# A change to a kernel

A Trainium2 kernel in Tile. Each change is traced through the code before it is run; then its result is given, and at the end why.

## The inputs

From the reference program:

~~~python
D_MODEL = 1024
BATCH = 1
SEQ = 1024
DEPTH = 2
N_A_LAYERS = (DEPTH + 1) // 2
N_B_LAYERS = DEPTH - N_A_LAYERS
HEAD_DIM = 64
N_HEADS = D_MODEL // HEAD_DIM
N_KV = 4
GQA_R = N_HEADS // N_KV
KV_DIM = N_KV * HEAD_DIM
NUM_BUCKETS = 32
MAX_DISTANCE = 2048
CMP_BLOCK = 32
CMP_STRIDE = 16
CMP_HIDDEN = 256
SEL_BLOCK = 64
SEL_TOPN = 8
SEL_Q_CHUNK = 16
FORCE_BONUS = 100.0
WIN = 256
BAND_BLOCK = 128
DILATIONS = ((128, 1), (512, 4), (2048, 16))
N_DIL = len(DILATIONS)
FFN_HIDDEN = -(-8 * D_MODEL // (3 * 256)) * 256
RMS_EPS = 1e-6
NEG_INF = -1e30
A_IN_DIM = D_MODEL + 6 * KV_DIM + 3 * N_HEADS
B_Q_DIM = N_DIL * D_MODEL
SHARED_KV_DIM = N_DIL * 2 * KV_DIM
kernel_name = "yoco_nsa_dilated_hybrid"
_drawn_inputs = setup_inputs
def setup_inputs(seed: int = 0) -> dict:
    key = jax.random.key(seed)
    ks = jax.random.split(key, 20)
    f32 = jnp.float32
    nrm = lambda k, shape, s: s * jax.random.normal(k, shape, f32)
    w = lambda k, shape, fan_in: jax.random.normal(k, shape, f32) * fan_in ** -0.5
    gain = lambda k, shape: 1.0 + 0.05 * jax.random.normal(k, shape, f32)
    cmp_in = CMP_BLOCK * HEAD_DIM
    return {
        "x": jax.random.normal(ks[0], (BATCH, SEQ, D_MODEL), f32),
        "rel_bias": nrm(ks[1], (NUM_BUCKETS, N_HEADS), 0.5),
        "norm_mix": gain(ks[2], (DEPTH, D_MODEL)),
        "norm_ffn": gain(ks[3], (DEPTH, D_MODEL)),
        "a_w_in": w(ks[4], (N_A_LAYERS, D_MODEL, A_IN_DIM), D_MODEL),
        "a_b_gate": nrm(ks[5], (N_A_LAYERS, 3 * N_HEADS), 0.1),
        "a_pe_k": nrm(ks[6], (N_A_LAYERS, CMP_BLOCK, HEAD_DIM), 0.1),
        "a_w1_k": w(ks[7], (N_A_LAYERS, cmp_in, CMP_HIDDEN), cmp_in),
        "a_w2_k": w(ks[8], (N_A_LAYERS, CMP_HIDDEN, HEAD_DIM), CMP_HIDDEN),
        "a_pe_v": nrm(ks[9], (N_A_LAYERS, CMP_BLOCK, HEAD_DIM), 0.1),
        "a_w1_v": w(ks[10], (N_A_LAYERS, cmp_in, CMP_HIDDEN), cmp_in),
        "a_w2_v": w(ks[11], (N_A_LAYERS, CMP_HIDDEN, HEAD_DIM), CMP_HIDDEN),
        "a_w_out": w(ks[12], (N_A_LAYERS, D_MODEL, D_MODEL), D_MODEL),
        "kv_norm": gain(ks[13], (D_MODEL,)),
        "kv_w": w(ks[14], (D_MODEL, SHARED_KV_DIM), D_MODEL),
        "b_w_q": w(ks[15], (N_B_LAYERS, D_MODEL, B_Q_DIM), D_MODEL),
        "b_w_out": w(ks[16], (N_B_LAYERS, D_MODEL, D_MODEL), D_MODEL),
        "ffn_w_up": w(ks[17], (DEPTH, D_MODEL, 2 * FFN_HIDDEN), D_MODEL),
        "ffn_w_down": w(ks[18], (DEPTH, FFN_HIDDEN, D_MODEL), FFN_HIDDEN),
        "final_norm": gain(ks[19], (D_MODEL,)),
    }
def setup_inputs(seed=0):
    import zlib
    import numpy as np
    out = dict(_drawn_inputs(seed))
    spreads = {}
    factors = {'norm_mix': 3.182, 'a_b_gate': 5.109, 'a_pe_k': 8.0, 'kv_norm': 5.706}
    for name, (base, spread) in spreads.items():
        noise = np.random.default_rng([zlib.crc32(name.encode()), seed]).standard_normal(out[name].shape)
        drawn = base * np.exp(spread * noise) if base else spread * noise
        out[name] = __import__('jax').numpy.asarray(drawn.astype(out[name].dtype))
    for name, factor in factors.items():
        out[name] = (out[name] * factor).astype(out[name].dtype)
    return out
~~~

## The kernel

This version passes the check below. Parts that the changes do not touch are left out, as marked.

~~~python
import math
from contextlib import ExitStack
import numpy as np
import concourse.bass as bass
import concourse.tile as tile
from concourse import mybir
from concourse._compat import with_exitstack
F32 = mybir.dt.float32
F32R = mybir.dt.float32r
BF = mybir.dt.bfloat16
AF = mybir.ActivationFunctionType
OP = mybir.AluOpType
AX = mybir.AxisListType
PS = bass.MemoryType.PSUM
DR = bass.MemoryType.DRAM
S = 1024
D = 1024
NT = S // 128
KC = D // 128
H = 16
G = 4
DH = 64
FH = 2816
NJ = FH // 128
BIG = 1e30
NS, NP = 3, 3
LA, L1, L2 = 1151, 511, 255
WA, W1, W2 = 1152, 512, 256
# ... lines 29 to 44 left out
    d1 = 255 - np.arange(L1)
# ... lines 46 to 65 left out
    def __init__(self, tag, shape, dtype, where):
        self.tag, self.shape, self.dtype = tag, shape, dtype
        self.slots = [p for p, n in where for _ in range(n)]
        self.i = 0
    def tile(self):
        k = self.i % len(self.slots)
        self.i += 1
        return self.slots[k].tile(self.shape, self.dtype, name=f"{self.tag}{k}", bufs=1)
@with_exitstack
def trunk(ctx, tc, I, out, dbg=None):
    nc = tc.nc
    def pool(c, name, side="left", space=None):
        if space is not None:
            return c.enter_context(tc.tile_pool(name=name, bufs=1, space=space,
                                                **({} if space is DR else {"reuse_waits": "tile"})))
        return c.enter_context(tc.tile_pool(name=name, bufs=1, side=side, reuse_waits="tile"))
    f32 = lambda ap: ap.bitcast(F32)
    x_in = I["x"].rearrange("b s d -> (b s) d")
    out_v = out.rearrange("b s d -> (b s) d")
    dram = pool(ctx, "dram", space=DR)
    cst = pool(ctx, "cst")
    def dump(name, ap):
        if dbg is not None and name in dbg:
            nc.sync.dma_start(dbg[name], ap)
    ident = cst.tile([128, 128], F32, name="ident")
    nc.sync.dma_start(ident, I["ident"])
    eps = cst.tile([128, 1], F32, name="eps")
    nc.vector.memset(eps, 1e-6)
    def gain(name, ap):
        t = cst.tile([128, KC], F32, name=name)
        nc.gpsimd.dma_start(t, ap.rearrange("(k p) -> p k", p=128))
        return t
    g_mix = [gain(f"gmix{i}", I["norm_mix"][i]) for i in range(2)]
    g_ffn = [gain(f"gffn{i}", I["norm_ffn"][i]) for i in range(2)]
    g_kv = gain("gkv", I["kv_norm"])
    def split(H_, L_, src, scale=None):
        if scale is None:
            nc.scalar.activation(H_, src, AF.Copy)
            nc.vector.tensor_sub(L_, src, f32(H_))
        else:
            nc.scalar.activation(H_, src, AF.Copy, scale=scale)
            nc.vector.scalar_tensor_tensor(L_, src, scale, f32(H_), op0=OP.mult, op1=OP.subtract)
    class Weights:
        def __init__(self, where):
            self.rings = [Ring(t, [128, 1024], d, [(p, n[j]) for p, n in where])
                          for j, (t, d) in enumerate((("wraw", F32), ("wh", F32R), ("wl", F32R)))]
        def load(self, src, a, n, gains=None):
            raw, wh, wl = (r.tile() for r in self.rings)
            v = lambda t: t[:, :a * n].rearrange("p (a n) -> p a n", n=n)
            self.last = nc.sync.dma_start(v(raw), src.rearrange("(a p) n -> p a n", p=128))
            if gains is not None:
                nc.gpsimd.tensor_mul(v(raw), v(raw), gains.unsqueeze(2).to_broadcast([128, a, n]))
            split(wh[:, :a * n], wl[:, :a * n], raw[:, :a * n])
# ... lines 119 to 129 stand in the diff
        ss = p.tile([128, 1], F32, name="nss", bufs=4)
        nc.scalar.activation(junk, xt, AF.Square, accum_out=ss)
        rs = p.tile([128, 1], F32, name="nrs", bufs=4)
        nc.scalar.activation(rs, ss, AF.Sqrt, bias=eps, scale=1.0 / D)
        nc.vector.reciprocal(rs, rs)
        return rs
    def norm_to_hT(p, psp, xget, gains, hH, hL):
        for hf in range(2):
            xs = []
            for t in range(4 * hf, 4 * hf + 4):
                xt = xget(t)
                xn = p.tile([128, D], F32, name="nxn", bufs=4)
                rs = row_scale(p, xt, xn)
                nc.vector.tensor_scalar(xn, xt, rs, None, op0=OP.mult)
                xs.append(xn)
            for k in range(KC):
                pt = mmtile(psp)
                for i in range(4):
                    nc.tensor.transpose(pt[:, i * 128:(i + 1) * 128], xs[i][:, k * 128:(k + 1) * 128], ident)
                split(hH[k][:, hf * 512:(hf + 1) * 512], hL[k][:, hf * 512:(hf + 1) * 512], pt,
                      None if gains is None else gains[:, k:k + 1])
    def alloc_hT(p):
        return ([p.tile([128, S], F32R, name=f"hH{k}") for k in range(KC)],
                [p.tile([128, S], F32R, name=f"hL{k}") for k in range(KC)])
    def proj_T(psp, w, hT, evac):
        (wh, wl), (hH, hL) = w, hT
        for hf in range(2):
            ps = mmtile(psp)
            tk = slice(hf * 512, (hf + 1) * 512)
            for k in range(KC):
                mm3(ps, (wh[:, k], wl[:, k]), (hH[k][:, tk], hL[k][:, tk]), k == 0, k == KC - 1)
            evac(ps, hf)
    def tok_proj(psp, ws, n, hT, tokens, evac):
        hH, hL = hT
        for t in range(NT):
            ps = mmtile(psp)
            tk = tokens(t)
            for k in range(KC):
                mm3(ps[:, :n], (hH[k][:, tk], hL[k][:, tk]), ws[k], k == 0, k == KC - 1)
            evac(t, ps)
    def wide(weights, src, n, na, gains=None):
        ws, k = [], 0
# ... lines 172 to 178 left out
    natural = lambda t: slice(t * 128, (t + 1) * 128)
    NL = LA + L1 + L2
    sA = dram.tile([H, 128 * (WA + 1)], F32, name="sA")
    sR = dram.tile([H, NL], F32, name="sR")
    s1 = dram.tile([H, 128 * (W1 + 2)], F32, name="s1")
    s2 = dram.tile([H, 128 * (W2 + 1)], F32, name="s2")
# ... lines 185 to 192 left out
        for lo in range(0, NL, 512):
# ... lines 194 to 200 left out
    def bias_skewed(t, lo, n, pitch, h, prev):
        a, r = t[:], sR[:]
        dst = bass.AP(tensor=a.tensor, offset=a.offset + h * a.ap[0][0], ap=[[a.ap[0][0], 4], [pitch, 128], [1, n]])
        src = bass.AP(tensor=r.tensor, offset=r.offset + h * NL + lo, ap=[[NL, 4], [0, 128], [1, n]])
        with after(prev):
            nc.sync.dma_start(dst, src)
# ... lines 207 to 210 left out
        ps = psp.tile([128, 512], F32, name="pt", bufs=NP)
# ... lines 212 to 218 left out
    def evac_o(p, po, dst):
        ov = po[:].rearrange("p (c e q) -> p c e q", e=2, q=128)
        tmp = p.tile([128, 2, 128], F32, name="ot", bufs=2)
        for e in range(2):
            own, oth = slice(64 * e, 64 * e + 64), slice(64 - 64 * e, 128 - 64 * e)
            nc.scalar.activation(tmp[own], ov[oth, :, e, :], AF.Copy)
            nc.vector.tensor_add(dst[own], ov[own, :, e, :], tmp[own])
    def pipelined(jobs, lag=1):
        waiting = []
        for j in jobs:
            waiting.append(j())
            if len(waiting) > lag:
                waiting.pop(0)()
        for b in waiting:
            b()
    def store_heads(dst, t, cols):
        for b in range(2):
            for z in range(2):
                nc.gpsimd.dma_start(dst(b, z)[:, cols], f32(t[z][b * 64:(b + 1) * 64]))
    qS = dram.tile([H, 128, S], F32, name="qS")
    kS = dram.tile([2, G, 2, DH, S], F32, name="kS")
# ... lines 240 to 246 stand in the diff
    vc = ares.tile([128, G, 128], F32R, name="vc")
    hctx = ExitStack()
    hT = alloc_hT(pool(hctx, "hTa", "right"))
    ppctx = ExitStack()
    psp = pool(ppctx, "pp", space=PS)
    with ExitStack() as c:
        wts = Weights([(pool(c, "pw", "right"), (3, 5, 5))])
        with ExitStack() as c2:
            np_ = pool(c2, "pn")
            def xget(t):
                xt = np_.tile([128, D], F32, name="nx", bufs=3)
                nc.sync.dma_start(xt, x_in[t * 128:(t + 1) * 128])
                return xt
            norm_to_hT(np_, psp, xget, g_mix[0], *hT)
        cctx = ExitStack()
        cp = pool(cctx, "pc")
        st = pool(c, "pst", "right")
        def evac_c(kc2, ch):
            def f(ps, hf):
                for b in range(2):
                    g = 2 * ch + b
                    src = ps[b * 64:(b + 1) * 64]
# ... lines 269 to 274 left out
        def blocks_proj(i):
            kc2 = cp.tile([128, G, S + 16], F32, name="kc2")
            nc.gpsimd.memset(kc2[:, :, S - 1:], 0.0)
            for ch in range(2):
                c0 = 1024 + 256 * i + 128 * ch
# ... lines 280 to 309 left out
                hl = cp.tile([128, 2, 256], F32R, name="hl")
# ... lines 311 to 325 left out
            def f(t, ps):
                vt = st.tile([128, G, 128], F32R, name="vt", bufs=2)
                split(vt[:, :, 0:64], vt[:, :, 64:128], ps[:, :256].rearrange("p (g d) -> p g d", d=64))
                nc.gpsimd.dma_start(vS[i, t], f32(vt))
                if i == 1:
                    nc.vector.tensor_copy(gates[:, t, :], ps[:, 256:304])
# ... lines 332 to 335 left out
        steps = compress(0, kc2, wts)
# ... lines 337 to 345 left out
        for _ in steps:
# ... lines 347 to 349 left out
            def f(ps, hf):
                t = [st.tile([128, 512], F32R, name=n, bufs=2) for n in ("sth", "stl")]
                split(*t, ps)
                store_heads(lambda b, z: kS[i, 2 * ch + b, z], t, slice(hf * 512, (hf + 1) * 512))
            return f
        def evac_q(ch):
            def f(ps, hf):
                t = [st.tile([128, 512], F32R, name=n, bufs=2) for n in ("sth", "stl")]
                split(*t, ps, -DH ** -0.5)
                store_heads(lambda b, z: qS[2 * ch + b, z * 64:(z + 1) * 64], t, slice(hf * 512, (hf + 1) * 512))
# ... lines 360 to 365 left out
        steps = compress(1, kc2, wts)
# ... lines 367 to 371 left out
        for _ in steps:
# ... lines 373 to 378 left out
        for ch in range(2, 8):
# ... lines 380 to 382 left out
    oT = pool(oT_ctx, "oTa", "right").tile([128, KC, S], F32, name="oT")
    with ExitStack() as c:
        kB = pool(c, "aB")
        wk = pool(c, "aw")
        psp = pool(c, "ap", space=PS)
# ... lines 388 to 403 left out
        def load_group(g):
            Q, T, TW = [], [], []
            K = [[rK.tile() for _ in range(2)] for _ in range(2)]
# ... lines 407 to 435 left out
        def cmp_job(g, t):
            Q, T, TW, C, K, V = grp[g]
# ... lines 438 to 478 left out
                s2_ = wk.tile([128, 16], F32, name="s2", bufs=2)
# ... lines 480 to 482 left out
                mt = psp.tile([128, 512], F32, name="pt", bufs=NP)
# ... lines 484 to 487 left out
            dg = wk.tile([128, 4], F32, name="dg", bufs=3)
# ... lines 489 to 496 left out
        def dense_job(g, t, br, hp):
            Q, T, TW, C, K, V = grp[g]
# ... lines 499 to 526 left out
            for e in range(2):
                nc.scalar.activation(P[:, e, :n], P[:, e, :n], AF.Exp, bias=mm[:, e:e + 1], scale=-1.0,
                                     accum_out=sm[:, e:e + 1])
# ... lines 530 to 533 left out
            def back():
                po = po_[g, t]
                for b0 in range(0, nb, 2):
                    bs = range(b0, min(b0 + 2, nb))
                    th, tl = transposed(wk, psp, [P[:, e, b * 128:(b + 1) * 128] for b in bs for e in range(2)], 128)
                    for i, b in enumerate(bs):
                        last = br == 1 and b == nb - 1
                        cs = slice(i * 256, (i + 1) * 256)
                        o_ = po[:, hp * 256:(hp + 1) * 256]
                        v_ = V[br - 1][:, k0 + b, :]
                        nc.tensor.matmul(o_, v_, th[:, cs], start=False, stop=False, skip_group_check=True)
                        nc.tensor.matmul(o_, v_, tl[:, cs], start=False, stop=last, skip_group_check=True)
                if br == 1 and hp == 1:
                    evac_o(wk, po, oT[:, 2 * g:2 * g + 2, tok(t)])
            return back
        def jobs():
            load_group(0)
            yield lambda: cmp_job(*units[0])
            for i, u in enumerate(units):
                if u[1] == 1 and u[0] + 1 < G:
                    load_group(u[0] + 1)
                yield lambda: dense_job(*u, 2, 0)
                if i + 1 < len(units):
                    yield lambda: cmp_job(*units[i + 1])
                yield lambda: dense_job(*u, 2, 1)
                yield lambda: dense_job(*u, 1, 0)
# ... lines 560 to 686 stand in the diff
        psp = pool(c, "bp", space=PS)
        crows = [bB.tile([128, S], F32R, name=f"crow{i}") for i in range(2)]
        rs_f = wk.tile([128, 4, 128], F32, name="rows", bufs=1)
        nc.sync.dma_start(rs_f, I["rowsel"])
        rowsel = bB.tile([128, 4, 128], F32R, name="rowsel")
        nc.vector.tensor_copy(rowsel, rs_f)
        for crow in crows:
            for a in range(2):
                nc.scalar.activation(crow[:, a * 512:(a + 1) * 512], rs_f, AF.Copy, scale=0.0)
        rQ = [Ring(f"Q{i}", [128, S], F32R, [(bB if i == 0 else bA, 4)]) for i in range(3)]
        rK = [Ring(f"K{i}", [128, S], F32R, [(bB if i == 0 else bA, 2)]) for i in range(3)]
        rV = [Ring(f"V{i}", [128, NT, 128], F32R, [(bB if i == 0 else bA, 1)]) for i in range(3)]
        rT0 = Ring("T0", [128, 256], F32, [(bB, 5)])
        rT12 = Ring("T12", [128, 384], F32, [(bA, 4), (bB, 4)])
        grp = {}
        def load(i, g):
            Q = [rQ[i].tile() for _ in range(4)]
            K = [rK[i].tile() for _ in range(2)]
            V = rV[i].tile()
# ... lines 706 to 712 left out
        def load_T12(g, e):
            T = []
# ... lines 715 to 720 left out
        def load_T0(g):
            T = []
# ... lines 723 to 731 left out
            P = wk.tile([128, 2, 384], F32, name="P", bufs=4)
# ... lines 733 to 793 left out
                px = psp.tile([128, 512], F32, name="pt", bufs=NP)
# ... lines 795 to 799 left out
            px = psp.tile([128, 512], F32, name="pt", bufs=NP)
# ... lines 801 to 805 left out
            cc = wk.tile([128, NT, 8], F32, name="cc", bufs=2)
# ... lines 807 to 820 left out
                px = psp.tile([128, 512], F32, name="pt", bufs=NP)
# ... lines 822 to 830 left out
                        px = psp.tile([128, 512], F32, name="pt", bufs=NP)
# ... lines 832 to 835 left out
        def jobs():
# ... lines 837 to 842 left out
            for g in range(G):
                grp["st", g] = (wk.tile([128, NT, 8], F32, name="st12", bufs=2),
                                wk.tile([128, NT, 8], F32, name="st0", bufs=2),
                                wk.tile([128, 2, S], F32, name="o12", bufs=2))
                for r in range(8):
# ... lines 848 to 851 left out
                    if r == 1:
                        load(0, g)
                        load_T0(g)
                merges[g] = merge(g)
                for t in range(NT):
                    for hp in range(2):
                        yield lambda: near_job(g, t, hp)
                    if t in (2, 4):
                        next(merges[g])
                    if t == 1 and g + 1 < G:
                        loads12(g + 1)
        merges = {}
        pipelined(jobs())
        for _ in merges[G - 1]:
# ... lines 866 to 882 stand in the diff
def kernel(**inputs):
    import concourse.bacc as bacc
    from concourse.bass_utils import run_bass_kernel_spmd
    nc = bacc.Bacc("TRN2", target_bir_lowering=False, num_devices=1)
    arrays, aps = {}, {}
    consts = shape_constants()
    for name in _INS + list(consts):
        a = np.ascontiguousarray(inputs[name] if name in _INS else consts[name])
        arrays[f"in_{name}_dram"] = a
        aps[name] = nc.dram_tensor(f"in_{name}_dram", a.shape, mybir.dt.from_np(a.dtype), kind="ExternalInput").ap()
    o = nc.dram_tensor("out_0_dram", (1, S, D), F32, kind="ExternalOutput").ap()
# ... lines 894 to 897 left out
~~~

## The check

Each version is built for the chip and then run in the instruction-level simulator with its race detector on. The run must end, and the outputs must be finite and agree with the reference within bounds. A version can fail by a data race, a semaphore race, a deadlock, NaN or inf, wrong values, a read of memory that it has not written, or a refusal by the build. The simulator fills memory that was never written with NaN and refuses most reads of bytes that still belong to an earlier tile. Tile gives a tile its slot at its first write; tiles of one tag take their slots in the order in which the code first writes them, while other ready work may be reordered; a deadlock over slots is found when the kernel is built.

## Change 1, to the kernel above

~~~diff
--- before.py
+++ after.py
@@ -119,11 +119,11 @@
             return v(wh), v(wl)
     def after(prev):
         return tc.issue_after(prev.ins) if prev is not None else ExitStack()
-    def mm3(ps, lhs, rhs, first, last):
+    def mm3(ps, lhs, rhs, first, last, shared=False):
         (lh, ll), (rh, rl) = lhs, rhs
-        nc.tensor.matmul(ps, lh, rh, start=first, stop=False)
-        nc.tensor.matmul(ps, lh, rl, start=False, stop=False)
-        nc.tensor.matmul(ps, ll, rh, start=False, stop=last)
+        nc.tensor.matmul(ps, lh, rh, start=first, stop=False, skip_group_check=bool(shared))
+        nc.tensor.matmul(ps, lh, rl, start=False, stop=False, skip_group_check=bool(shared))
+        nc.tensor.matmul(ps, ll, rh, start=False, stop=last, skip_group_check=bool(shared))
     def mmtile(psp):
         return psp.tile([128, 512], F32, name="mm", bufs=4)
     def row_scale(p, xt, junk):
@@ -240,7 +240,7 @@
     vS = dram.tile([2, NT, 128, G, 128], F32, name="vS")
     W = I["a_w_in"][0]
     actx, oT_ctx, kctx = ExitStack(), ExitStack(), ExitStack()
-    ares = pool(actx, "ares", "right")
+    ares = pool(actx, "ares")
     gates = ares.tile([128, NT, 48], F32, name="gates")
     kcH = ares.tile([128, G, DH], F32R, name="kcH")
     kcL = ares.tile([128, G, DH], F32R, name="kcL")
@@ -560,127 +560,498 @@
                 yield lambda: dense_job(*u, 1, 1)
         pipelined(jobs())
     kctx.close()
+    actx.close()
     dump("oT", oT)
-    def out_proj(weights, psp, hT, xr, w):
-        hH, hL = hT
-        for hf in range(2):
-            for k in range(KC):
-                tk = slice(hf * 512, (hf + 1) * 512)
-                split(hH[k][:, tk], hL[k][:, tk], oT[:, k, tk])
-        for hf in range(2):
-            ws = wide(weights, w[:, hf * 512:(hf + 1) * 512], 512, 2)
-            def evac(t, ps):
-                xs = xr[:, t, hf * 512:(hf + 1) * 512]
-                nc.vector.tensor_add(xs, xs, ps)
-            tok_proj(psp, ws, 512, hT, natural, evac)
-    def ffn(p, weights, psp, hT, xr, layer):
+    class Pairs:
+        def __init__(self, p, n):
+            self.p, self.n = p, n
+        def __call__(self, src, eng=None):
+            h, l = [self.p.tile([128, 512], F32R, name=n_, bufs=self.n) for n_ in ("ph", "pl")]
+            nc.scalar.activation(h, src, AF.Copy)
+            (eng or nc.vector).tensor_sub(l, src, f32(h))
+            return h, l
+    class Turns:
+        def __init__(self, parts):
+            self.parts, self.i = parts, 0
+        def __call__(self):
+            self.i += 1
+            return self.parts[(self.i - 1) % len(self.parts)]
+    def part(t, i):
+        return t[0][:, i * 128:(i + 1) * 128], t[1][:, i * 128:(i + 1) * 128]
+    def staged(steps):
+        run = None
+        for prep in steps:
+            nxt = prep()
+            if run is not None:
+                run()
+            run = nxt
+        run()
+    def bank_of(ps, name):
+        return ps.tile([128, 512], F32, name=name, bufs=1)
+    def rows_steps(ps, spare, pairs, tmp, blocks, xr):
+        X, tA, tB = [], [], []
+        n = len(blocks)
+        def step(ops, onX, where, sums=None, whole=False):
+            def operands(i):
+                if sums is not None:
+                    sums(i, *blocks[i])
+                return pairs(ops[0](i)), pairs(ops[1](i))
+            def prep():
+                ready = [operands(0)]
+                def run():
+                    if whole:
+                        ready.extend(operands(i) for i in range(1, n))
+                        order = [(i, t) for t in range(4) for i in range(n)]
+                    else:
+                        order = [(i, t) for i in range(n) for t in range(4)]
+                    banks = X if onX else [bank_of(ps, spare[t % len(spare)]) for t in range(4)]
+                    if onX == 1:
+                        X.extend(bank_of(ps, f"dx{t}") for t in range(4))
+                    for i, t in order:
+                        if i == len(ready):
+                            ready.append(operands(i))
+                        a, b = ready[i]
+                        mm3(banks[t], part(a, t), b, i == 0 and onX != 2, i == n - 1, onX)
+                        if i == n - 1:
+                            for r, c in where:
+                                xs = xr[:, 4 * r + t, c * 512:(c + 1) * 512]
+                                nc.vector.tensor_add(xs, xs, banks[t])
+                return run
+            return prep
+        def sums1(i, a, b):
+            (a11, a21, a12, a22), (b11, b12, b21, b22) = a, b
+            tA.append(tmp("a", i))
+            tB.append(tmp("b", i))
+            nc.gpsimd.tensor_add(tA[i], a21, a22)
+            nc.gpsimd.tensor_sub(tB[i], b12, b11)
+            nc.gpsimd.tensor_sub(a21, a11, a21)
+            nc.gpsimd.tensor_sub(b12, b22, b12)
+        def sums2(i, a, b):
+            (a11, a21, a12, a22), (b11, b12, b21, b22) = a, b
+            nc.gpsimd.tensor_sub(tA[i], tA[i], a11)
+            nc.gpsimd.tensor_sub(tB[i], b22, tB[i])
+            nc.gpsimd.tensor_sub(a12, a12, tA[i])
+            nc.gpsimd.tensor_sub(b21, b21, tB[i])
+        A = lambda j: lambda i: blocks[i][0][j]
+        B = lambda j: lambda i: blocks[i][1][j]
+        T = lambda i: tA[i], lambda i: tB[i]
+        return [step((A(0), B(0)), 1, [(0, 0)]),
+                step((A(2), B(2)), 0, [(0, 0)]),
+                step(T, 0, [(1, 1), (0, 1)], sums1),
+                step(T, 2, [(0, 1)], sums2),
+                step((A(2), B(3)), 0, [(0, 1)]),
+                step((A(1), B(1)), 2, [(1, 1)]),
+                step((A(3), B(2)), 2, [(1, 0)], whole=True)]
+    class Blocks:
+        def __init__(self):
+            self.ops = {}
+        def add(self, p, names):
+            for n in names:
+                self.ops[n] = [tuple(p.tile([128, 512], F32R, name=f"{n}{z}{i}") for z in "hl") for i in range(4)]
+        def split_own(self, name, i, src):
+            h, l = self.ops[name][i]
+            nc.scalar.activation(h, src, AF.Copy)
+            nc.vector.tensor_sub(l, src, f32(h))
+        def scaled(self, tmp, xt, dg):
+            ss = cst.tile([128, 2], F32, name="nss2", bufs=4)
+            for h in range(2):
+                xh, junk = xt[:, h * 512:(h + 1) * 512], tmp("junk")
+                if h == 0:
+                    nc.scalar.activation(junk, xh, AF.Square, accum_out=ss[:, 0:1])
+                else:
+                    nc.vector.tensor_tensor_reduce(out=junk, in0=xh, in1=xh, scale=1.0, scalar=0.0, op0=OP.mult,
+                                                   op1=OP.add, accum_out=ss[:, 1:2])
+            nc.vector.tensor_add(ss[:, 0:1], ss[:, 0:1], ss[:, 1:2])
+            nc.scalar.activation(ss[:, 0:1], ss[:, 0:1], AF.Sqrt, bias=eps, scale=1.0 / D)
+            nc.vector.reciprocal(ss[:, 0:1], ss[:, 0:1])
+            nc.vector.tensor_scalar(dg, ident, ss[:, 0:1], None, op0=OP.mult)
+        def half(self, tmp, ps, banks, xr, gains, hf, raws=None):
+            gain = lambda k: 1.0 if gains is None else gains[:, k:k + 1]
+            banks = Turns(banks)
+            if hf == 1:
+                self.b12, self.b22, self.s = raws[0:4], raws[4:8], raws[8:12]
+            def prep():
+                dgs = tmp("dg")
+                dg = [dgs[:, j * 128:(j + 1) * 128] for j in range(4)]
+                for j in range(4):
+                    self.scaled(tmp, xr[:, 4 * hf + j, :], dg[j])
+                def run():
+                    for i in range(4):
+                        for k in (i, i + 4):
+                            pt = bank_of(ps, banks())
+                            for j in range(4):
+                                nc.tensor.matmul(pt[:, j * 128:(j + 1) * 128],
+                                                 xr[:, 4 * hf + j, k * 128:(k + 1) * 128], dg[j],
+                                                 start=True, stop=True)
+                            if hf == 0:
+                                h, l = self.ops["B11" if k < 4 else "B21"][i]
+                                split(h, l, pt, None if gains is None else gain(k))
+                            else:
+                                nc.scalar.activation((self.b12, self.b22)[k // 4][i], pt, AF.Copy, scale=gain(k))
+                                if k < 4:
+                                    nc.vector.scalar_tensor_tensor(self.s[i], pt, gain(k), f32(self.ops["B11"][i][0]),
+                                                                   op0=OP.mult, op1=OP.subtract)
+                    if hf == 1:
+                        self.sums("T1")
+                return run
+            return prep
+        def sums(self, name):
+            V, P = nc.vector, nc.gpsimd
+            for i in range(4):
+                e = P if i % 2 else V
+                b12, b22, s_ = self.b12[i], self.b22[i], self.s[i]
+                src = s_
+                if name == "T1":
+                    e.tensor_sub(s_, s_, f32(self.ops["B11"][i][1]))
+                elif name == "T2":
+                    e.tensor_sub(s_, b22, s_)
+                elif name == "T3":
+                    e.tensor_sub(b12, b22, b12)
+                    src = b12
+                elif name == "T4":
+                    h, l = self.ops["B21"][i]
+                    e.tensor_sub(s_, f32(h), s_)
+                    e.tensor_add(s_, s_, f32(l))
+                else:
+                    src = b22
+                self.split_own(name, i, src)
+        def first_steps(self, steps, norm):
+            def with_sums(step, name):
+                def prep():
+                    run = step()
+                    self.sums(name)
+                    return run
+                return prep
+            need = dict(m6="T2", m7="T3", m4="T4", m3="B22")
+            out = [f if n not in need else with_sums(f, need[n]) for n, f in steps]
+            return out[:2] + [norm] + out[2:]
+    def cols_steps(ps, banks, order, pairs, tmp, ops, load, done, view=lambda x: x):
+        st = {}
+        nx, ny1, ny2 = banks
+        bank = lambda n, name: st.setdefault(n, bank_of(ps, name)) if n not in st else st[n]
+        def blk(b, a, name, first):
+            for i in range(4):
+                mm3(b, part(a, i), ops[name][i], first and i == 0, i == 3, True)
+        def m1():
+            st["W"] = load()
+            a = pairs(st["W"][0])
+            def run():
+                blk(bank("x", nx), a, "B11", True)
+                st["d0"] = tmp("d0")
+                nc.scalar.activation(st["d0"], view(st["x"][:]), AF.Copy)
+            return run
+        def m2():
+            a = pairs(st["W"][1])
+            def run():
+                y = bank_of(ps, ny1)
+                blk(y, a, "B21", True)
+                nc.vector.tensor_add(st["d0"], st["d0"], view(y[:]))
+                done(0, 0, st["d0"])
+            return run
+        def s1():
+            if "s1" not in st:
+                a11, a12, a21, a22 = st["W"]
+                st["s1"] = tmp("s1")
+                nc.gpsimd.tensor_add(st["s1"], a21, a22)
+                nc.gpsimd.tensor_sub(a21, a11, a21)
+            return st["s1"]
+        def m5():
+            a = pairs(s1())
+            def run():
+                blk(bank("y", ny2), a, "T1", True)
+            return run
+        def m6():
+            a11, a12, a21, a22 = st["W"]
+            s = s1()
+            s2 = tmp("s2") or s
+            nc.gpsimd.tensor_sub(s2, s, a11)
+            a = pairs(s2)
+            nc.gpsimd.tensor_sub(a12, a12, s2)
+            def run():
+                blk(bank("x", nx), a, "T2", False)
+                st["d1"] = tmp("d1")
+                nc.scalar.activation(st["d1"], view(st["x"][:]), AF.Copy)
+            return run
+        def m7():
+            a = pairs(st["W"][2])
+            def run():
+                blk(bank("x", nx), a, "T3", False)
+                st["c"] = tmp("c")
+                nc.scalar.activation(st["c"], view(st["x"][:]), AF.Copy)
+                nc.vector.tensor_add(st["c"], st["c"], view(st["y"][:]))
+            return run
+        def m4():
+            a = pairs(st["W"][3])
+            def run():
+                blk(bank("x", nx), a, "T4", False)
+                done(1, 0, st["x"])
+            return run
+        def m3():
+            a = pairs(st["W"][1])
+            def run():
+                blk(bank("y", ny2), a, "B22", False)
+                nc.vector.tensor_add(st["d1"], st["d1"], view(st["y"][:]))
+                done(0, 1, st["d1"])
+                done(1, 1, st["c"])
+            return run
+        fs = dict(m1=m1, m2=m2, m3=m3, m4=m4, m5=m5, m6=m6, m7=m7)
+        return [(n, fs[n]) for n in order.split()]
+    def out_proj(p, ps, xr, oT, w, norm):
+        raw = [p.tile([128, 1024], F32, name=f"ow{k}") for k in range(KC)]
+        for i in range(4):
+            for k in (i, i + 4):
+                nc.sync.dma_start(raw[k], w[k * 128:(k + 1) * 128, :])
+        lo, hi = slice(0, 512), slice(512, 1024)
+        blocks = [((oT[:, i, lo], oT[:, i, hi], oT[:, i + 4, lo], oT[:, i + 4, hi]),
+                   (raw[i][:, lo], raw[i][:, hi], raw[i + 4][:, lo], raw[i + 4][:, hi])) for i in range(4)]
+        steps = rows_steps(ps, ("dr0", "dr1", "ux", "uy"), Pairs(p, 6),
+                           lambda s, i: p.tile([128, 512], F32, name=f"t{s}{i}"), blocks, xr)
+        staged(steps[:6] + [norm] + steps[6:])
+    def ffn(p, scratch, ps, B, xr, layer):
         up, down = I["ffn_w_up"][layer], I["ffn_w_down"][layer]
-        hH, hL = hT
-        for j0 in range(0, NJ, 2):
-            uT, dw = [], []
-            for j in range(j0, j0 + 2):
-                wa = weights.load(up[:, j * 128:(j + 1) * 128], KC, 128)
-                wb = weights.load(up[:, FH + j * 128:FH + (j + 1) * 128], KC, 128)
-                halves = []
-                for hf in range(2):
-                    tk = slice(hf * 512, (hf + 1) * 512)
-                    pa, pb = mmtile(psp), mmtile(psp)
-                    for ps, (wh, wl) in ((pa, wa), (pb, wb)):
-                        for k in range(KC):
-                            mm3(ps, (wh[:, k], wl[:, k]), (hH[k][:, tk], hL[k][:, tk]), k == 0, k == KC - 1)
-                    u = p.tile([128, 512], F32, name="u", bufs=2)
-                    nc.scalar.activation(u, pa, AF.Silu)
-                    nc.vector.tensor_mul(u, u, pb)
-                    uh = p.tile([128, 512], F32R, name="uh", bufs=6)
-                    ul = p.tile([128, 512], F32R, name="ul", bufs=6)
-                    split(uh, ul, u)
-                    halves.append((uh, ul))
-                uT.append(halves)
-                dw.append(weights.load(down[j * 128:(j + 1) * 128, :], 1, 1024))
-            if layer == 0 and 2 <= j0 < 18:
-                a = ((s1, LA, L1, W1 + 2), (s2, LA + L1, L2, W2 + 1))[(j0 - 2) // 8]
-                bias_skewed(*a, (j0 - 2) // 2 % 4 * 4, weights.last)
-            for t in range(NT):
-                for hf in range(2):
-                    ps = psp.tile([128, 512], F32, name="dn", bufs=4)
-                    for i in range(2):
-                        uh, ul = uT[i][t // 4]
-                        us = slice((t % 4) * 128, (t % 4 + 1) * 128)
-                        wh, wl = dw[i]
-                        ds = slice(hf * 512, (hf + 1) * 512)
-                        mm3(ps, (uh[:, us], ul[:, us]), (wh[:, 0, ds], wl[:, 0, ds]), i == 0, i == 1)
-                    xs = xr[:, t, hf * 512:(hf + 1) * 512]
-                    nc.vector.tensor_add(xs, xs, ps)
+        pairs = Pairs(p, 5)
+        own = lambda n, bufs=1: p.tile([128, 512], F32, name=n, bufs=bufs)
+        wu, ut = Turns(scratch[0:7]), Turns(scratch[7:13])
+        misc = dict(c=scratch[13], s1=scratch[14], dg=scratch[13], s2=None)
+        wd = Turns([p.tile([128, 512], F32, name=f"wd{i}")[:] for i in range(3)] + scratch[15:])
+        raws = [own("ta")[:], own("tb")[:]] + scratch[5:7] + wd.parts + scratch[9:13]
+        raw = {}
+        def load_up(j, q):
+            t = wu()
+            r, c = q % 2 * 512, q // 2 * FH + j * 128
+            nc.sync.dma_start(t.rearrange("p (a n) -> p a n", n=128),
+                              up[r:r + 512, c:c + 128].rearrange("(a p) n -> p a n", p=128))
+            raw.setdefault(j, []).append(t)
+        def load_down(j):
+            w = []
+            for k in (j, j + 1):
+                for c in range(2):
+                    w.append(wd())
+                    last = nc.sync.dma_start(w[-1], down[k * 128:(k + 1) * 128, c * 512:(c + 1) * 512])
+            return w, last
+        def hidden(j, u):
+            def load():
+                if j + 1 < NJ:
+                    for q in range(3 if j else 1):
+                        load_up(j + 1, q)
+                return raw[j]
+            def tmp(n):
+                if n in ("d0", "d1"):
+                    u.append(ut())
+                    return u[-1]
+                return misc[n]
+            def done(a, r, C):
+                t = u[base + r]
+                if a == 0:
+                    nc.scalar.activation(t, C, AF.Silu)
+                else:
+                    nc.vector.tensor_mul(t, t, C)
+            base = 2 * (j % 2)
+            steps = cols_steps(ps, ("ux", "uy", "uy"), "m1 m2 m5 m6 m7 m4 m3", pairs, tmp, B.ops, load, done)
+            def m4(f=steps[5][1]):
+                if j + 1 < NJ:
+                    for q in range(3 if j else 1, 4):
+                        load_up(j + 1, q)
+                return f()
+            steps[5] = "m4", m4
+            return steps
+        def down_steps(j, u):
+            st = {}
+            def first():
+                w, last = load_down(j)
+                if layer == 0 and 2 <= j < 18:
+                    a = ((s1, LA, L1, W1 + 2), (s2, LA + L1, L2, W2 + 1))[(j - 2) // 8]
+                    bias_skewed(*a, (j - 2) // 2 % 4 * 4, last)
+                st["s"] = rows_steps(ps, ("dr0", "dr1"), pairs, lambda s, i: own("t" + s), [(tuple(u), tuple(w))], xr)
+                return st["s"][0]()
+            return [first] + [lambda i=i: st["s"][i]() for i in range(1, 7)]
+        for q in range(4):
+            load_up(0, q)
+        seq, prev = [], []
+        for j in range(0, NJ, 2):
+            u = []
+            us = [hidden(j, u), hidden(j + 1, u)]
+            if j == 0:
+                norm = B.half(lambda n: misc["s1" if n == "junk" else n], ps, ("dr0", "dr1", "dx0", "dx1"), xr,
+                              g_ffn[layer], 1, raws)
+                us[0] = [("", f) for f in B.first_steps(us[0], norm)]
+            for i, (n, f) in enumerate(us[0] + us[1]):
+                seq.append(f)
+                if i % 2 and prev:
+                    seq.append(prev.pop(0))
+            seq += prev
+            prev = down_steps(j, u)
+        staged(seq)
+        def last(pz, after_tile, norm):
+            pairs = Pairs(pz, 8)
+            w = [pairs(t) for t in load_down(NJ - 2)[0]]
+            banks = Turns(["dx0", "dx1", "dx2", "dx3"])
+            run = None
+            for hf in range(2):
+                a = [pairs(u[hf]), pairs(u[2 + hf])]
+                if hf == 1 and norm is not None:
+                    run = norm()
+                for t in range(4):
+                    if t == 2 and run is not None:
+                        run()
+                    for c in range(2):
+                        bank = bank_of(ps, banks())
+                        for k in range(2):
+                            mm3(bank, part(a[k], t), w[2 * k + c], k == 0, k == 1)
+                        xs = xr[:, 4 * hf + t, c * 512:(c + 1) * 512]
+                        nc.vector.tensor_add(xs, xs, bank)
+                    after_tile(4 * hf + t)
+        return last
     xS = dram.tile([S, D], F32, name="xS")
     qB = dram.tile([3, H, 128, S], F32, name="qB")
     kBs = dram.tile([3, G, 2, DH, S], F32, name="kBs")
     vBs = dram.tile([3, NT, 128, G, 128], F32, name="vBs")
-    def mix_out_ffn(layer, w, x_src, close_oT, tail):
-        c = ExitStack()
-        with ExitStack() as cw:
-            weights = Weights([(pool(cw, "fw0"), (2, 2, 2)), (pool(cw, "fw1"), (1, 4, 3))])
-            cx = ExitStack()
-            xr = pool(cx, "fx").tile([128, NT, D], F32, name="xr")
-            np_ = pool(cx, "fn")
+    second = ("T1", "T2", "T3", "T4", "B22")
+    def dense(layer, w, x_src, oT, tail):
+        lo, hi = slice(0, 512), slice(512, 1024)
+        scratch = [oT[:, 4 * b + i, h] for h in (lo, hi) for b in range(2) for i in range(4)]
+        with ExitStack() as c:
+            xr = pool(c, "fx").tile([128, NT, D], F32, name="xr")
             for t in range(NT):
                 nc.sync.dma_start(xr[:, t, :], x_src[t * 128:(t + 1) * 128])
-            with ExitStack() as cp:
-                psp = pool(cp, "fps", space=PS)
-                with ExitStack() as c2:
-                    out_proj(weights, psp, alloc_hT(pool(c2, "fo")), xr, w)
-                close_oT()
-                dump(f"x{layer}a", xr)
-                hctx = ExitStack()
-                hT = alloc_hT(pool(hctx, "fh", "right"))
-                norm_to_hT(np_, psp, lambda t: xr[:, t, :], g_ffn[layer], *hT)
-                with ExitStack() as c2:
-                    ffn(pool(c2, "fu"), weights, psp, hT, xr, layer)
-                dump(f"x{layer}b", xr)
-                return tail(weights, cw, cx, hctx, psp, np_, hT, xr)
-    bctx = ExitStack()
-    def project_B(weights, cw, cx, hctx, psp, np_, hT, xr):
-        for t in range(NT):
-            nc.gpsimd.dma_start(xS[t * 128:(t + 1) * 128], xr[:, t, :])
-        norm_to_hT(np_, psp, lambda t: xr[:, t, :], None, *hT)
-        cx.close()
-        st = pool(hctx, "bst", "right")
-        def permuted(m, scale, dst):
-            t = [st.tile([128, S], F32R, name=n, bufs=2) for n in ("sth", "stl")]
-            def f(ps, hf):
-                n = 512 // m
-                v = lambda a: a[:].rearrange("p (r j) -> p r j", r=m)[:, :, hf * n:(hf + 1) * n]
-                split(v(t[0]), v(t[1]), ps[:].rearrange("p (j r) -> p r j", r=m), scale)
-                if hf == 1:
-                    store_heads(dst, t, slice(0, S))
-            return f
-        kvw = I["kv_w"]
-        orders = (natural, lambda t: slice(512 * (t % 2) + t // 2, 512 * (t % 2) + 512, 4), lambda t: slice(t, S, 8))
-        for i, m in ((1, 4), (2, 8), (0, 1)):
-            for ch in range(2):
-                proj_T(psp, weights.load(kvw[:, i * 512 + ch * 128:i * 512 + (ch + 1) * 128], KC, 128, g_kv), hT,
-                       permuted(m, None, lambda b, z: kBs[i, 2 * ch + b, z]))
-            def evac(t, ps):
-                vt = st.tile([128, G, 128], F32R, name="vt", bufs=3)
-                split(vt[:, :, 0:64], vt[:, :, 64:128], ps[:, :256].rearrange("p (g d) -> p g d", d=64))
-                nc.gpsimd.dma_start(vBs[i, t], f32(vt))
-            tok_proj(psp, wide(weights, kvw[:, i * 512 + 256:i * 512 + 512], 256, 4, g_kv), 256, hT, orders[i], evac)
-        cw.close()
-        wq = Weights([(pool(hctx, "bwq", "right"), (2, 4, 4))])
-        pools = pool(bctx, "bA")
+            ps = pool(c, "fps", space=PS)
+            B = Blocks()
+            B.add(pool(c, "fb", "right"), ("B11", "B21"))
+            with ExitStack() as c2:
+                p = pool(c2, "fo")
+                out_proj(p, ps, xr, oT, w, B.half(lambda n: p.tile([128, 512], F32, name=n), ps,
+                                                  ("dr0", "dr1", "ux", "uy"), xr, g_ffn[layer], 0))
+            dump(f"x{layer}a", xr)
+            with ExitStack() as cu:
+                p = pool(cu, "fu")
+                with ExitStack() as ch:
+                    B.add(pool(ch, "fb2", "right"), second)
+                    last = ffn(p, scratch, ps, B, xr, layer)
+                with ExitStack() as ch:
+                    pz = pool(ch, "fz", "right")
+                    begin, finish = tail
+                    last(pz, *begin(pz, ps, B, xr))
+            dump(f"x{layer}b", xr)
+            finish(c, ps, B, xr, scratch)
+    def begin_B(p, ps, B, xr):
+        keep = lambda t: nc.gpsimd.dma_start(xS[t * 128:(t + 1) * 128], xr[:, t, :])
+        return keep, B.half(lambda n: p.tile([128, 512], F32, name=n), ps, ("dr0", "dr1", "ux", "uy"), xr, None, 0)
+    def project_B(c, ps, B, xr, scratch):
+        B.add(pool(c, "fb2", "right"), second)
+        p = pool(c, "bq")
+        pairs = Pairs(p, 5)
+        held = dict(d00=scratch[13], d01=scratch[14], x1=scratch[15])
+        own = lambda n: held[n] if n in held else p.tile([128, 512], F32, name=n)[:]
+        wu, vts = Turns(scratch[0:10]), Turns(scratch[10:13])
+        chunk = Turns([xr[:, k:k + 2, :] for k in (0, 4, 6, 2)])
+        raws = scratch[8:13] + [scratch[14], scratch[15], own("nr")] + [xr[:, k, h * 512:(h + 1) * 512]
+                                                                        for k in (2, 3) for h in range(2)]
+        kvw, wq = I["kv_w"], I["b_w_q"][0]
+        jobs = []
+        for i in (1, 2, 0):
+            jobs.append(("k", i, 0, kvw, 512 * i, g_kv))
+            jobs.append(("v", i, 0, kvw, 512 * i + 256, g_kv))
         for g in range(G):
-            for i, m in ((1, 8), (2, 8), (0, 1)):
-                for ch in (2 * g, 2 * g + 1):
-                    c0 = i * 1024 + ch * 128
-                    proj_T(psp, wq.load(I["b_w_q"][0][:, c0:c0 + 128], KC, 128, g_mix[1]), hT,
-                           permuted(m, -DH ** -0.5, lambda b, z: qB[i, 2 * ch + b, z * 64:(z + 1) * 64]))
-        hctx.close()
-        return pools
-    def out_close():
-        oT_ctx.close()
-        actx.close()
-    bA = mix_out_ffn(0, I["a_w_out"][0], x_in, out_close, project_B)
-    oT_ctx = ExitStack()
+            for i in (1, 2, 0):
+                jobs.append(("q", i, g, wq, 1024 * i + 256 * g, g_mix[1]))
+        raw = {}
+        def load(n):
+            kind, i, g, w, c0, gains = jobs[n]
+            raw[n] = []
+            for q in range(4):
+                t = wu()
+                v = t.rearrange("p (a n) -> p a n", n=128)
+                k, cc = q % 2 * 4, c0 + q // 2 * 128
+                nc.sync.dma_start(v, w[k * 128:(k + 4) * 128, cc:cc + 128].rearrange("(a p) n -> p a n", p=128))
+                nc.gpsimd.tensor_mul(v, v, gains[:, k:k + 4].unsqueeze(2).to_broadcast([128, 4, 128]))
+                raw[n].append(t)
+        def rows_out(n):
+            kind, i, g, w, c0, gains = jobs[n]
+            m = 8 if i == 2 or kind == "q" and i == 1 else (4 if i == 1 else 1)
+            scale = -DH ** -0.5 if kind == "q" else None
+            out = {}
+            def done(a, r, C):
+                if a not in out:
+                    t = chunk()
+                    out[a] = t[:, 0, :].bitcast(F32R), t[:, 1, :].bitcast(F32R)
+                t = out[a]
+                k = 512 // m
+                v = lambda x: x.rearrange("p (r j) -> p r j", r=m)[:, :, r * k:(r + 1) * k]
+                split(v(t[0]), v(t[1]), C[:].rearrange("p (j r) -> p r j", r=m), scale)
+                if r == 1:
+                    for b in range(2):
+                        for z in range(2):
+                            dst = qB[i, 4 * g + 2 * a + b, z * 64:(z + 1) * 64] if kind == "q" else \
+                                kBs[i, 2 * a + b, z]
+                            nc.gpsimd.dma_start(dst, f32(t[z][b * 64:(b + 1) * 64]))
+            return done
+        def tokens_out(n):
+            i = jobs[n][1]
+            got = {}
+            def done(a, r, C):
+                got[a, r] = C
+                if (a, r) == (1, 0):
+                    got[a, r] = (place if i == 2 else lambda x: x)(own("x1"))
+                    nc.scalar.activation(got[a, r], view_of(n)(C[:]), AF.Copy)
+                if (a, r) != (1, 1):
+                    return
+                banks = Turns(["dx0", "dx1", "dx2", "dx3"])
+                for t in range(NT):
+                    if i == 0:
+                        hf, cols = t // 4, lambda x: x[:, (t % 4) * 128:(t % 4 + 1) * 128]
+                    elif i == 1:
+                        hf, cols = t % 2, lambda x: x[:, t // 2:512:4]
+                    else:
+                        hf = t % 2
+                        cols = lambda x: x.rearrange("p j r -> p r j")[:, t - hf:t - hf + 2, :] \
+                            .rearrange("p r j -> p (r j)")
+                    pt = bank_of(ps, banks())
+                    for s in range(2):
+                        nc.tensor.transpose(pt[:, s * 128:(s + 1) * 128], cols(got[s, hf]), ident)
+                    vt = vts().bitcast(F32R).rearrange("p (g d) -> p g d", d=128)
+                    split(vt[:, :, 0:64], vt[:, :, 64:128], pt[:, :256].rearrange("p (g d) -> p g d", d=64))
+                    if i < 2:
+                        nc.gpsimd.dma_start(vBs[i, t], f32(vt))
+                    else:
+                        for s in range(2):
+                            nc.gpsimd.dma_start(vBs[i, t - hf + s, hf * 64:(hf + 1) * 64],
+                                                f32(vt[s * 64:(s + 1) * 64]))
+            return done
+        def view_of(n):
+            return (lambda x: x.rearrange("p (j r) -> p j r", r=8)) if jobs[n][:2] == ("v", 2) else (lambda x: x)
+        place = lambda x: x.rearrange("p (r j) -> p j r", r=8)
+        def tmp_of(n):
+            def tmp(name):
+                t = own(name + str(n % 2) if name == "d0" else name)
+                return place(t) if jobs[n][:2] == ("v", 2) and name in ("d0", "d1", "c") else t
+            return tmp
+        load(0)
+        seq, end = [], []
+        for n in range(len(jobs)):
+            def first(n=n):
+                return raw[n]
+            done = tokens_out(n) if jobs[n][0] == "v" else rows_out(n)
+            s = cols_steps(ps, (("ux", "uy")[n % 2], "dr0", "dr1"), "m1 m2 m6 m5 m7 m4 m3", pairs, tmp_of(n), B.ops,
+                           first, done, view_of(n))
+            def m6(f=s[2][1], n=n):
+                if n + 1 < len(jobs):
+                    load(n + 1)
+                return f()
+            s[2] = "m6", m6
+            if n == 0:
+                norm = B.half(lambda name: own("s2" if name == "junk" else "c"), ps, ("dr0", "dr1", "dx0", "dx1"), xr,
+                              None, 1, raws)
+                seq += B.first_steps(s, norm)
+            else:
+                fs = [f for _, f in s]
+                seq += fs[:2] + end + fs[2:5]
+                end = fs[5:]
+        staged(seq + end)
+    dense(0, I["a_w_out"][0], x_in, oT, (begin_B, project_B))
+    oT_ctx.close()
+    oT_ctx, bctx = ExitStack(), ExitStack()
     oT = pool(oT_ctx, "oTb", "right").tile([128, KC, S], F32, name="oTb")
+    bA = pool(bctx, "bA", "right")
     with ExitStack() as c:
         bB = pool(c, "bB")
         wk = pool(c, "bw")
@@ -866,17 +1237,18 @@
             pass
     bctx.close()
     dump("oTb", oT)
-    def final(weights, cw, cx, hctx, psp, np_, hT, xr):
-        gb = np_.tile([128, D], F32, name="gb")
+    def begin_final(p, ps, B, xr):
+        gb = p.tile([128, D], F32, name="gb")
         nc.gpsimd.dma_start(gb, I["final_norm"].unsqueeze(0).to_broadcast([128, D]))
-        for t in range(NT):
-            o_ = np_.tile([128, D], F32, name="nxn", bufs=4)
-            rs = row_scale(np_, xr[:, t, :], o_)
-            nc.vector.scalar_tensor_tensor(o_, xr[:, t, :], rs, gb, op0=OP.mult, op1=OP.mult)
+        def tile_done(t):
+            xt = xr[:, t, :]
+            o_ = p.tile([128, D], F32, name="nxn", bufs=2)
+            rs = row_scale(p, xt, o_)
+            nc.vector.scalar_tensor_tensor(o_, xt, rs, gb, op0=OP.mult, op1=OP.mult)
             nc.sync.dma_start(out_v[t * 128:(t + 1) * 128], o_)
-        cx.close()
-        hctx.close()
-    mix_out_ffn(1, I["b_w_out"][0], xS, oT_ctx.close, final)
+        return tile_done, None
+    dense(1, I["b_w_out"][0], xS, oT, (begin_final, lambda *a: None))
+    oT_ctx.close()
 _INS = ["x", "rel_bias", "norm_mix", "norm_ffn", "a_w_in", "a_b_gate", "a_pe_k", "a_w1_k", "a_w2_k", "a_pe_v",
         "a_w1_v", "a_w2_v", "a_w_out", "kv_norm", "kv_w", "b_w_q", "b_w_out", "ffn_w_up", "ffn_w_down",
         "final_norm"]
~~~

### Trace

1. Hunks in order.
 - `mm3` gains `shared`, passed only to `skip_group_check`.
 - `ares` moves to the left side, and `actx.close()` now follows `kctx.close()`.
 - The dense part is rewritten. `Pairs` tags `ph`/`pl` and `Turns` rings over sixteen [128,512] slices of oT (`scratch`) appear. Seven-product block multiplication comes in as `rows_steps` and `cols_steps`. PSUM names are `dx0..3`, `dr0`, `dr1`, `ux`, `uy`.
 - `out_proj`, `ffn` and `project_B` are rewritten, `dense` is new, and oTb/bA are reopened.
 - The final norm runs per tile through `tile_done`.

2. PSUM. Eight names at `bufs=1`, each [128,512] F32 (2 KiB), make exactly eight banks. In `rows_steps` with `spare=("dr0","dr1")` and n=1, tile t=2 reuses dr0 only after the t=0 `tensor_add`, which is emitted first. In `out_proj` n=4, but the spare list has four names. `X` starts with `i == 0 and onX != 2`, so steps of kind 2 add onto bits already set. That matches the Trainium skill's PSUM page.

3. Algebra of `rows_steps`. sums1 gives tA=a21+a22, tB=b12-b11, a21=a11-a21, b12=b22-b12. sums2 gives tA-=a11, tB=b22-tB, a12-=tA, b21-=tB. Quadrant (0,1) receives P5, X=P1+P6, and a12'·b22. Quadrant (1,1) receives P5 and X+P7. Quadrant (1,0) receives X+a22·b21', the sign being already inside b21'. All four are right. `cols_steps` has the same products with T1..T4 from `sums`, and they agree too.

4. Slots in `out_proj`. `Pairs(p, 6)`, while the last step has `whole=True` and n=4, so eight pairs are written in total. Is that a cycle? Product (t=0,i=3) needs pairs 7 and 8, which need the slots of pairs 1 and 2. Their last readers are (3,0). Those matmuls go to X[1..3], other banks, and depend on nothing in (0,3). As other ready work may be reordered, (1,0), (2,0), (3,0) can be placed and the slots freed. This leaves some doubt but no necessary cycle.

5. Space in `ffn`, in bytes per partition. xr 32768, oT 32768, fb 32768, fb2 5·4·2·2048=81920, pairs 5·2·2048=20480, ta and tb 4096, wd 6144: together 210944. The cst tiles visible are ident 512, eps, five gains of 32 and nss2, under 900 with padding. That is about 211800 against about 212800. It fits on the printed lines; further cst tiles in omitted lines cannot be judged. `project_B` has 32768·3+81920+20480 plus c, d1, s1, s2, nr at 10240, also 210944.

6. Norm operands. `nc.tensor.matmul(pt, xr, dg)` takes two F32 operands in SBUF with diagonal dg, giving the scaled transpose. In `out_proj`, the norm's prep comes after the run of step index 4, so both column halves of rows 0..3 are already in xr.

7. Ring `wu` (scratch 0..6). j=0 uses 0,1,2,3; j=1 uses 4,5,6,0; j=2 uses 1,2,3,4. The fourth load of j+1 lands on a11 of j. It is issued in m4's prep, after m6's `tensor_sub(s2, s, a11)`. For j=0, scratch 5 and 6 hold b12 until T3 in m7's prep, and `load_up(1,1..)` comes in m4's prep. That ring holds. `raws` also covers scratch 9..12, last needed by T4 in m4's prep of j=0; j=1's d0 is written later.

8. Ring `wd` (four parts). `load_down(j)` is called in the first down step and writes all four. The previous pair's last down step has already prepped, so nothing is lost there.

9. Ring `ut` (scratch 7..12, six parts). Each hidden block takes one part for d0 (in m1's run) and one for d1 (in m6's run). Pair j=0,1: u = parts 0,1,2,3. Pair j=2,3: parts 4,5,0,1. Are parts 0 and 1 free when j=3 takes them? The down steps D0..D6 of the first pair are merged by `if i % 2 and prev`, after h1, h3, h5, h7, h9, h11, h13. h0..h6 belong to j=2, and h7..h13 to j=3: m1 m2 m5 m6 m7 m4 m3.

10. Part 0, a11 of the first pair. Its last use is sums2, in D3's prep. `staged` does `nxt = prep()` and then `run()` of the previous step. Around h7: prep h7, run h6; prep D3, run h7. D3's prep, reading a11, is emitted before h7's run, which writes d0 of j=3. It closes by one step.

11. Part 1, a21 of the first pair: `[(tuple(u), tuple(w))]` unpacks as (a11, a21, a12, a22), so a21=u[1]. It becomes a11-a21 in sums1 (D2) and is read last by `step((A(1), B(1)), 2, [(1, 1)])`, index 5, in D5's prep. D5 stands after h11. The order is: prep h10, run D4; prep h11, run h10; prep D5, run h11. The run of h10 is m6 of j=3: `st["d1"] = tmp("d1")` calls `ut()`, the eighth call, returning part 7 mod 6 = 1. Then `nc.scalar.activation(st["d1"], view(st["x"][:]), AF.Copy)` writes over it.

12. Does an earlier copy save it? `pairs(ops[0](i))` is made only in D5's own prep, with `prep()` of index 5 called from `lambda i=i: st["s"][i]()`. No other step copies a21. D5 therefore multiplies the partial d1 of j=3 (P1+P6 of the gate) by b22-b12. Tile orders the accesses as written: the write first, then the read. It is neither a race nor an unwritten read. The bytes are finite but belong to another value.

13. Reach. X takes the false P7 and is added to quadrant (1,1), then through step 7 to (1,0): rows 512..1023 of xr, all columns. A middle pair, j=8,9: u starts at call 16, parts 4,5,0,1. The next pair takes 2,3,4,5, its fourth part being 5, again u[1]. The last pair that goes through `down_steps`, j=18,19, is likewise hit by j=21. Only `last` (j=20,21) is clean. Nine or more pairs per layer are wrong by an amount of the order of the product itself.

14. Remaining places. In `project_B`, `wu` 0..9, d00/d01/x1 in scratch 13..15, and `chunk` over xr are each reused after their last readers; xr rows 2,3 serve as `s` only after rows 0..3 were normalised and sent to xS. The v transposes for i=1 and i=2 match the old token orders. `last` needs 4+2+2=8 pairs and has eight.

15. Weighing. The slot count in step 4 and the tight space are possible build failures, neither shown. The overwrite in step 11 follows from emission order and holds on every schedule. The forecast is finite, wrong outputs from the FFN on half the tokens.

Verdict before the run: it gives wrong values (chance of passing: 6 in 100).

### Result

The version read memory that it had not written, or went out of bounds.

~~~text
RuntimeError: Attempt to read data for sbuf tensor nr_16262 (id: 2530) accessed memory that's potentially conflicting with
  - wd0_10846 (line 816, id: 1844)
~~~

## Trying a fix

The message says that a read of `nr` found bytes that still belong to `wd0`. `own("nr")` is `raws[7]`, so `b22[3]`, first written by the run of `B.half(..., 1, raws)`. `first_steps` puts `norm` after m2, and `staged` emits the next prep before that run. The new order string "m1 m2 m6 m5 m7 m4 m3" makes the next prep m6, whose `self.sums("T2")` reads `b22` and `s` first. A repair has to put m5 between norm and m6 for `n == 0`, as `ffn` does, with the label at `s[2]` kept true. Steps 11 and 12 already show a second slip of prep against run, in `ffn`: index 5 reads `u[1]` too late. Swapping indices 4 and 5 in `down_steps` alone mends it; `out_proj` needs its order for `norm`.

~~~diff
--- before.py
+++ after.py
@@ -865,5 +865,5 @@
                 st["s"] = rows_steps(ps, ("dr0", "dr1"), pairs, lambda s, i: own("t" + s), [(tuple(u), tuple(w))], xr)
                 return st["s"][0]()
-            return [first] + [lambda i=i: st["s"][i]() for i in range(1, 7)]
+            return [first] + [lambda i=i: st["s"][i]() for i in (1, 2, 3, 5, 4, 6)]
         for q in range(4):
             load_up(0, q)
@@ -1032,5 +1032,6 @@
                 return raw[n]
             done = tokens_out(n) if jobs[n][0] == "v" else rows_out(n)
-            s = cols_steps(ps, (("ux", "uy")[n % 2], "dr0", "dr1"), "m1 m2 m6 m5 m7 m4 m3", pairs, tmp_of(n), B.ops,
+            order = "m1 m2 m6 m5 m7 m4 m3" if n else "m1 m2 m5 m6 m7 m4 m3"
+            s = cols_steps(ps, (("ux", "uy")[n % 2], "dr0", "dr1"), order, pairs, tmp_of(n), B.ops,
                            first, done, view_of(n))
             def m6(f=s[2][1], n=n):
@@ -1038,5 +1039,5 @@
                     load(n + 1)
                 return f()
-            s[2] = "m6", m6
+            s[2] = s[2][0], m6
             if n == 0:
                 norm = B.half(lambda name: own("s2" if name == "junk" else "c"), ps, ("dr0", "dr1", "dx0", "dx1"), xr,
~~~

For job 0 the emission becomes m5's prep, norm's run, m6's prep, so T1 and all of `b22` and `s` are written before T2 reads them. `load(1)` moves to m5's prep and fills scratch 4..7, apart from `raws`. In `ffn`, a21 is copied in D4's prep, before h10's run; a12 stays whole until D5. No tile is added. What may remain is a fault that the early stop hid, in the second half of `project_B` or in layer 1. Chance of passing: 80 in 100.

The patched version passed the check.

The run confirms that `nr` and the other operands of T2 are now written before they are read, and that the outputs agree with the reference; the patched version was not run on a chip. It cures the fault by the order of emission alone. It gives up the m6-first order for job 0 and the old order of two down products. The `down_steps` hunk was not tested alone. The "has to" of the try is too strict: by the code, placing `norm` before m2 in `first_steps` would also put its run before m6's prep, untried.

## Why change 1 failed

By the code, `staged` emits a step's prep before the previous step's run, so a prep must not read what the run of the step just before it has still to write. Before the change `norm_to_hT` was emitted whole ahead of every projection. In `ffn` the same order asks that a ring part be read in a prep emitted before the run that refills it. A chip would be harmed too (not run): T2 would be formed from stale bytes and never rebuilt, and T4 would use a wrong `s_`.

The trace in hindsight. Step 3 checked only the algebra of `cols_steps` ("T1..T4 from `sums`, and they agree too"). Step 14 passed `project_B` on buffer reuse. Neither applied the `staged` order to `norm`, although steps 10 and 11 used that order for the down steps. It was assumed that T1 precedes T2. Step 14's "only after rows 0..3 were normalised" looked at the old contents of `s`, not at who fills `s` and `b22`.

The overwrite in steps 9 to 13 recounts correctly: counted from one, `ut()` call 4p+8 takes the same part as call 4p+2, for p from 0 to 9, so for ten pairs per layer. The patched version does not have it, because its down steps take the a21 product ahead of that write. Wrong values from it alone are likely, not run. Step 15's forecast of a finite run with wrong outputs was false for this version, because the read of `nr` stops it in `project_B` of the first layer.

To carry over. Where steps are split into prep and run and the next prep is issued before the previous run, list for each step that is inserted or moved, and for the steps around it, what its prep reads. Check that the writer has been emitted by then, so is not in the run of the step just before it or of a later one, and that no run already emitted has overwritten the buffer.
